# A change to a kernel

A Trainium2 kernel in Tile. Each change is traced through the code before it is run; then its result is given, and at the end why.

## The inputs

From the reference program:

~~~python
D_MODEL = 2048
BATCH = 1
SEQ = 512
DEPTH = 1
CHUNK = 64
N_META = 16
HEAD_DIM = 128
SB_HEADS = 8
FOX_HEADS = 8
SB_WIDTH = SB_HEADS * HEAD_DIM
FOX_WIDTH = FOX_HEADS * HEAD_DIM
MIX_WIDTH = SB_WIDTH + FOX_WIDTH
C_IN = 3 * SB_WIDTH + 4 * FOX_WIDTH + FOX_HEADS
Q_BLOCK = 128
PEER_HEADS = 8
PEER_TOPK = 16
N_KEYS = 128
N_EXPERTS = N_KEYS * N_KEYS
D_KEY = 256
PEER_BLOCK = 128
EPS = 1e-6
kernel_name = "hymba_sbfox_peer_block"
_drawn_inputs = setup_inputs
def setup_inputs(seed: int = 0) -> dict:
    key = jax.random.key(seed)
    ks = jax.random.split(key, 15)
    f32 = jnp.float32
    nrm = lambda k, shape, s: jax.random.normal(k, shape, f32) * s
    gain = lambda k, shape: 1.0 + 0.02 * jax.random.normal(k, shape, f32)
    return {
        "x": nrm(ks[0], (BATCH, SEQ, D_MODEL), 1.0),
        "meta_tokens": nrm(ks[1], (N_META, D_MODEL), 1.0),
        "norm_mix": gain(ks[2], (DEPTH, D_MODEL)),
        "w_in": nrm(ks[3], (DEPTH, D_MODEL, C_IN), D_MODEL ** -0.5),
        "b_forget": jax.random.uniform(ks[4], (DEPTH, FOX_HEADS), f32, 1.0, 4.0),
        "fox_q_gain": gain(ks[5], (DEPTH, HEAD_DIM)),
        "fox_k_gain": gain(ks[6], (DEPTH, HEAD_DIM)),
        "sb_out_gain": gain(ks[7], (DEPTH, SB_WIDTH)),
        "fox_out_gain": gain(ks[8], (DEPTH, FOX_WIDTH)),
        "w_out": nrm(ks[9], (DEPTH, MIX_WIDTH, D_MODEL), MIX_WIDTH ** -0.5),
        "norm_ffn": gain(ks[10], (DEPTH, D_MODEL)),
        "peer_w_query": nrm(ks[11], (DEPTH, D_MODEL, PEER_HEADS * D_KEY), D_MODEL ** -0.5),
        "peer_sub_keys": nrm(ks[12], (DEPTH, PEER_HEADS, 2, N_KEYS, D_KEY // 2), (D_KEY // 2) ** -0.5),
        "peer_u": nrm(ks[13], (DEPTH, N_EXPERTS, D_MODEL), D_MODEL ** -0.5),
        "peer_v": nrm(ks[14], (DEPTH, N_EXPERTS, D_MODEL), PEER_HEADS ** -0.5),
    }
def setup_inputs(seed=0):
    import zlib
    import numpy as np
    out = dict(_drawn_inputs(seed))
    spreads = {}
    factors = {'fox_q_gain': 4.804,
     'fox_k_gain': 4.974,
     'sb_out_gain': 8.268,
     'fox_out_gain': 15.421,
     'norm_ffn': 8.418}
    for name, (base, spread) in spreads.items():
        noise = np.random.default_rng([zlib.crc32(name.encode()), seed]).standard_normal(out[name].shape)
        drawn = base * np.exp(spread * noise) if base else spread * noise
        out[name] = __import__('jax').numpy.asarray(drawn.astype(out[name].dtype))
    for name, factor in factors.items():
        out[name] = (out[name] * factor).astype(out[name].dtype)
    return out
~~~

## The kernel

This version passes the check below. Parts that the changes do not touch are left out, as marked.

~~~python
import math
from contextlib import ExitStack
import concourse.bass as bass
import concourse.tile as tile
from concourse import mybir
from concourse.masks import make_identity
from concourse._compat import with_exitstack
F32 = mybir.dt.float32
F32R = mybir.dt.float32r
F16 = mybir.dt.float16
BF16 = mybir.dt.bfloat16
I32 = mybir.dt.int32
U32 = mybir.dt.uint32
AF = mybir.ActivationFunctionType
OP = mybir.AluOpType
AX = mybir.AxisListType
PSUM = bass.MemoryType.PSUM
DRAM = bass.MemoryType.DRAM
P = 128
T = 512
NM = 16
S = T + NM
D = 2048
KD = D // P
NH = 8
NTB = T // P
TOPK = 16
PH = 8
TD0 = 128
TD = T - TD0
# ... lines 31 to 40 stand in the diff
    def __init__(self):
        self.q = {}
    def add(self, lane, gen, wait, m=False):
        self.q.setdefault(lane, []).append([gen, wait, m])
    def busy(self, lane):
        return bool(self.q.get(lane))
    def _step(self, lane):
        t = self.q[lane][0]
        try:
            t[1], t[2] = next(t[0])
        except StopIteration:
            self.q[lane].pop(0)
            return True
        return False
    def piece(self):
        m_used = False
        for lane in list(self.q):
            if not self.q[lane]:
                continue
            if self.q[lane][0][1] > 0:
                self.q[lane][0][1] -= 1
            while self.q[lane]:
                t = self.q[lane][0]
                if t[1] > 0 or (t[2] and m_used):
# ... lines 65 to 70 stand in the diff
                if self.q[lane]:
                    self._step(lane)
@with_exitstack
def hymba_peer(ctx: ExitStack, tc: tile.TileContext, xT, w_in, w_fl, b_fg, g_mix, g_q, g_k, g_merge,
               w_out, g_ffn, w_q, keysT, uT, u, v, out, dbg=None):
    nc = tc.nc
    dbg = dbg or {}
    def pool(name, bufs=1, **kw):
        return tc.tile_pool(name=name, bufs=bufs, **kw)
    cst = ctx.enter_context(pool("cst"))
    wp = ctx.enter_context(pool("wp", 3))
    bigx = ExitStack()
    big = bigx.enter_context(pool("big", 16))
    scr = ctx.enter_context(pool("scr", 1, space=DRAM))
    psZ = ctx.enter_context(pool("psZ", 2, space=PSUM))
    g_scr = scr.tile([NGB, P, P, GB], F32, name="g_scr")
    a_scr = scr.tile([NPRE, P, TD], F32, name="a_scr")
    h_scr = scr.tile([T, D], F32, name="h_scr")
    nc.scalar.preload_act_table_set("natural_log_exp_and_others")
    ident = cst.tile([P, P], F32, name="ident")
# ... lines 91 to 97 left out
    ones = cst.tile([P, P], F32, name="ones")
# ... lines 99 to 133 left out
    gmix = cst.tile([P, KD], F32, name="gmix")
# ... lines 135 to 142 left out
    scale = 1.0 / math.sqrt(P)
    nc.vector.tensor_scalar(gqs, gq, scale, None, op0=OP.mult)
    gk = cst.tile([P, 1], F32, name="gk")
    nc.sync.dma_start(gk, g_k)
    bfg = cst.tile([NH, 1], F32, name="bfg")
    nc.sync.dma_start(bfg, b_fg)
    def rsqrt(pl, ss, n, shape, tag):
        def tl(n):
            if callable(pl):
                return pl(shape, F32, n + tag)
            return pl.tile(shape, F32, name=n + tag, tag=n, bufs=1)
        va = tl("rs_v")
        nc.scalar.activation(va, ss, AF.Identity, bias=eps[:shape[0]], scale=1.0 / n)
        y = tl("rs_y")
        t = tl("rs_t")
        nc.scalar.activation(t, va, AF.Ln)
        nc.scalar.activation(y, t, AF.Exp, scale=-0.5)
        nc.vector.tensor_tensor(t, y, y, op=OP.mult)
        nc.vector.scalar_tensor_tensor(t, va, -0.5, t, op0=OP.mult, op1=OP.mult)
        nc.vector.scalar_tensor_tensor(y, t, 1.5, y, op0=OP.add, op1=OP.mult)
        return y
    def split(hi, lo, src, lo_eng=None):
        nc.scalar.copy(hi, src)
        (lo_eng or nc.vector).tensor_tensor(lo, src, hi.bitcast(F32), op=OP.subtract)
    lanes = Lanes()
    PE = {mybir.EngineType.PE}
    psfx = ExitStack()
    mnx = ExitStack()
    mnx.enter_context(tc.manual_schedule(engines=PE))
    psF = psfx.enter_context(pool("psF", 1, space=PSUM))
    def pj(name):
        return psF.tile([P, 512], F32, name=name, tag="pj", bufs=4)
    def pmisc(name):
        return psF.tile([P, 512], F32, name=name, tag="m", bufs=1)
# ... lines 177 to 183 stand in the diff
                wl = wp.tile([P, 4, P], F32R, name=f"wl_{nm}_{hf}{qd}", tag="wl", bufs=3)
                split(wh, wl, wr[:, qd * 4:qd * 4 + 4, :], lo_eng)
                for kk in range(4):
                    k = hf * 8 + qd * 4 + kk
                    for n, (wt, ht) in enumerate(((wh, hh), (wh, hl), (wl, hh))):
                        for i, (lo, hi) in enumerate(ranges):
                            nc.tensor.matmul(ps[i][:, :hi - lo], wt[:, kk, :], ht[k][:, lo:hi],
                                             start=(k == 0 and n == 0), stop=(k == KD - 1 and n == 2))
                lanes.piece()
        return ps
# ... lines 194 to 229 stand in the diff
        with ExitStack() as actx:
            at = actx.enter_context(pool("at", 2))
# ... lines 232 to 251 stand in the diff
            nc.scalar.activation(fa_, fa_, AF.Ln, bias=1.0)
            nc.vector.scalar_tensor_tensor(fa_, fb_, 0.0, fa_, op0=OP.min, op1=OP.subtract)
            nc.vector.memset(fb_, 1.0)
            fc_ = raw.tile([NH, S], F32, name="fc", tag="raw")
            nc.vector.tensor_tensor_scan(fc_, fb_, fa_, 0.0, op0=OP.mult, op1=OP.add)
            fch = qk.tile([NH, S], F32R, name="fch")
            fcl = qk.tile([NH, S], F32R, name="fcl")
            split(fch, fcl, fc_)
            ssg = [raw.tile([P, T], F32, name=f"ssg{i}", tag="ssm", bufs=2) for i in range(2)]
            def qk_tiles(h):
                r = {}
                for nm, w in (("q", T), ("k", S)):
                    r[nm + "h"] = at.tile([P, w], F32R, name=f"{nm}h{h}", tag=nm + "h")
                    r[nm + "l"] = at.tile([P, w], F32R, name=f"{nm}l{h}", tag=nm + "l")
                return r
# ... lines 267 to 273 stand in the diff
                        nc.tensor.transpose(pm[:, b, :], vt[:, NM + b * P:NM + b * P + P], ident)
                    split(vh[:, :4, :], vl[:, :4, :], pm)
                    yield 1, True
                    pm = pmisc(f"pvm{c}")
                    nc.tensor.transpose(pm[:NM, :P], vt[:, :NM], ident)
# ... lines 279 to 284 stand in the diff
                r = raw.tile([P, T], F32, name=f"o{c}", tag="raw")
                raws[c] = r
                nc.scalar.copy(r, po)
                sg = ssg[c // 8]
                if c % 8 == 0:
                    nc.gpsimd.tensor_tensor(sg, r, r, op=OP.mult)
                else:
                    sq = t2([P, T], F32, f"osq{c}")
                    nc.gpsimd.tensor_tensor(sq, r, r, op=OP.mult)
                    nc.gpsimd.tensor_tensor(sg, sg, sq, op=OP.add)
            def pass3(ah, al, bh, bl):
                return ((ah, bh), (ah, bl), (al, bh))
            units = [(P, 512, [(2, 0, 256), (3, 256, 256)]), (P, 384, [(1, 0, 128)]),
                     (P, 512, [(0, 0, 0)]), (NM, 512, [(4, 0, 0)])]
            def sb_att(c, q, vh, vl):
# ... lines 300 to 325 left out
                def summ(ui):
# ... lines 327 to 340 left out
                    wt = t2([P, 512], F32, f"w{c}_{ui}")
                    nc.scalar.activation(wt[:rows, :w], z[:rows, :w], AF.Exp)
                    wh = t2([P, 512], F32R, f"wh{c}_{ui}")
                    wl = t2([P, 512], F32R, f"wl{c}_{ui}")
# ... lines 345 to 348 left out
                def av(ui):
                    rows, w, blks = units[ui]
                    if ui == 0:
                        po.append(psF.tile([P, 512], F32, name=f"po{c}", tag="o", bufs=1))
                    wh, wl = wts[ui]
                    for bi, (b, off, t0) in enumerate(blks):
                        n = T - t0
                        for pi, (vv, ww) in enumerate(pass3(vh[:rows, b, :], vl[:rows, b, :], wh, wl)):
# ... lines 357 to 361 left out
                yield 2, False
                summ(0)
                yield 1, False
                av(0)
                zmm(2)
                summ(1)
                yield 1, False
                av(1)
                zmm(3)
                yield 2, False
                summ(2)
# ... lines 373 to 391 stand in the diff
                lanes.add("att", sb_att(c, q, vh, vl), 1)
            def fox_norm(h, nm, ps, rng, gn, q):
                off = rng[0][0]
                xs = []
# ... lines 396 to 404 stand in the diff
                        w = hi - lo
                        x, sq = xs[i]
                        pm = pmisc(f"pn{nm}{h}{i}")
                        nc.tensor.matmul(pm[:, :w], ones, sq[:, :w], start=True, stop=True)
                        y = rsqrt(t2, pm[:, :w], P, [P, w], f"{nm}{h}{i}")
                        nc.vector.scalar_tensor_tensor(x[:, :w], x[:, :w], gn, y, op0=OP.mult, op1=OP.mult)
                        split(q[nm + "h"][:, lo - off:hi - off], q[nm + "l"][:, lo - off:hi - off], x[:, :w])
                        if i + 1 < len(rng):
                            yield 1, True
                return g()
            def fox_att(h, q, vh, vl):
                c = 8 + h
                pts = [[at.tile([P, T - b * P], F32R, name=f"p{x}{c}{b}", tag=f"p{x}{b}", bufs=1)
                        for b in range(4)] for x in "hl"]
                pmt = [t2([NM, T], F32R, f"pm{x}{c}") for x in "hl"]
                pns = {}
                def zmm(tb):
                    wd = NM + P * (tb + 1)
                    rngs = [(0, wd)] if wd <= 512 else [(0, 272), (272, wd)]
                    zs = []
                    for ri, (lo, hi) in enumerate(rngs):
# ... lines 426 to 433 left out
                        if hi == wd:
                            nc.tensor.matmul(z[:, hi - lo - P:hi - lo], identb, mfx, start=False, stop=True,
                                             skip_group_check=True)
                    mx = at.tile([P, 4], F32, name=f"mx{c}{tb}", tag="mx", bufs=4)
                    for ri, (lo, hi) in enumerate(rngs):
                        nc.vector.reduce_max(mx[:, ri:ri + 1], zs[ri][:, :hi - lo], axis=AX.X)
                    if len(rngs) == 2:
                        nc.vector.tensor_tensor(mx[:, 0:1], mx[:, 0:1], mx[:, 1:2], op=OP.max)
                    nc.vector.tensor_scalar(mx[:, 2:3], mx[:, 0:1], -1.0, None, op0=OP.mult)
                    sm = at.tile([P, 4], F32, name=f"sm{c}{tb}", tag="sm", bufs=4)
                    pn = pns[tb] = t2([P, S], F32, f"pn{c}{tb}")
                    for ri, (lo, hi) in enumerate(rngs):
                        nc.scalar.activation(pn[:, lo:hi], zs[ri][:, :hi - lo], AF.Exp, bias=mx[:, 2:3],
                                             accum_out=sm[:, ri:ri + 1])
                    if len(rngs) == 2:
                        nc.vector.tensor_tensor(sm[:, 0:1], sm[:, 0:1], sm[:, 1:2], op=OP.add)
                    nc.vector.reciprocal(sm[:, 2:3], sm[:, 0:1])
# ... lines 451 to 457 stand in the diff
                        o = (tb - b) * P
                        split(pts[0][b][:, o:o + P], pts[1][b][:, o:o + P], pm[:, b * P:b * P + P])
                zmm(0)
                zmm(1)
                yield 2, True
                tr(0)
                zmm(2)
                yield 1, True
                tr(1)
                yield 1, True
                tr(2)
# ... lines 469 to 480 stand in the diff
                    t0 = 0 if b == 4 else b * P
                    ph, pl_ = (pmt[0], pmt[1]) if b == 4 else (pts[0][b], pts[1][b])
                    for pi, (vv, ww) in enumerate(pass3(vh[:rows, b, :], vl[:rows, b, :], ph, pl_)):
                        f = b == 4 and pi == 0
                        nc.tensor.matmul(po[:, t0:], vv, ww, start=f, stop=True, skip_group_check=not f)
                finish_head(c, po)
            def fox_head(h):
                c = 8 + h
                q = qk_tiles(c)
                for nm, ct, rng, gn in (("q", 24 + h, QR, gqs), ("k", 32 + h, KV, gk)):
                    ps = project(w_in[ct], hh, hl, rng, f"f{nm}{h}")
                    lanes.add("misc", fox_norm(h, nm, ps, rng, gn, q), 1, True)
# ... lines 493 to 502 stand in the diff
            for h in range(NH):
                sb_head(h)
            for h in range(NH):
                fox_head(h)
            for h in range(4):
                gate(h, t2([P, T], F32, f"ge{h}"))
            lanes.drain()
        fcx.close()
        pr = ctx.enter_context(pool("pr", 1, side="right"))
        hbn = pr.tile([P, D], F32, name="hbn")
        acc = pr.tile([P, D], F32, name="acc")
        g0 = pr.tile([P, P], F32, name="g0")
        dots = pr.tile([P, PH, TOPK], F32, name="dots")
        coef = pr.tile([P, PH, TOPK], F32, name="coef")
        idx0 = pr.tile([P, P], I32, name="idx0")
        bh, bl = [], []
        with ExitStack() as mctx:
            mg = mctx.enter_context(pool("mg", 16))
            mt = mctx.enter_context(pool("mt", 2))
            mh, ml = [None] * KD, [None] * KD
            def merge(i):
                ps = psF.tile([P, 512], F32, name=f"pgs{i}", tag="o", bufs=1)
                nc.tensor.matmul(ps, ones, ssg[i], start=True, stop=True)
                rs = rsqrt(mt, ps, NH * P, [P, T], f"g{i}")
                for h in range(NH):
                    c = i * 8 + h
                    m = mt.tile([P, T], F32, name=f"mx{c}", tag="mx", bufs=2)
                    nc.vector.scalar_tensor_tensor(m, raws[c], gmer[:, c:c + 1], rs, op0=OP.mult, op1=OP.mult)
# ... lines 531 to 547 stand in the diff
                split(a, b, hg)
                bh.append(a)
                bl.append(b)
                if c == 0:
                    nc.gpsimd.tensor_tensor(ss2, r, r, op=OP.mult)
                else:
                    sq = mt.tile([P, T], F32, name=f"s2q{c}", tag="ge")
                    nc.gpsimd.tensor_tensor(sq, r, r, op=OP.mult)
                    nc.gpsimd.tensor_tensor(ss2, ss2, sq, op=OP.add)
                def g():
                    pm = pmisc(f"ph{c}")
                    for b in range(NTB):
                        nc.tensor.transpose(pm[:, b * P:b * P + P], r[:, b * P:b * P + P], ident)
                    hn = mt.tile([P, T], F32, name=f"hn{c}", tag="hn", bufs=1)
                    nc.scalar.copy(hn, pm)
                    nc.sync.dma_start(h_scr.rearrange("(b p) (c d) -> c p b d", p=P, d=P)[c],
                                      hn.rearrange("p (b d) -> p b d", d=P))
                    yield 1, True
                    pm = pmisc(f"phg{c}")
                    nc.tensor.transpose(pm[:, :P], hg[:, :P], ident)
                    nc.scalar.copy(hbn[:, c * P:c * P + P], pm[:, :P])
                lanes.add("misc", g(), 1, True)
            first = [project(w_out[c], mh, ml, [(0, T)], f"wo{c}", hfs=(0,)) for c in range(3)]
            for c in range(KD):
                ps = project(w_out[c], mh, ml, [(0, T)], f"wo{c}", ps=first[c] if c < 3 else None,
# ... lines 573 to 587 stand in the diff
        dl = [hbd.tile([P, TD], F32R, name=f"dl{k}") for k in range(KD)]
        rtx = ExitStack()
        rtp = rtx.enter_context(pool("rtp", 1, side="right"))
        rt = [rtp.tile([P, 4, P], F32, name=f"rt{b}") for b in range(NDB)]
        res = rtp.tile([P, NTB, 3, P], F32, name="res")
# ... lines 593 to 603 stand in the diff
                lists = [(b, p) for b in range(NTB) for p in range(2)]
                for b, p in lists:
                    nc.vector.max(v1[:, b, p, 0:8], sc[p][:, b, :])
                for b, p in lists:
                    nc.vector.max_index(i1[:, b, p, 0:8], v1[:, b, p, 0:8], sc[p][:, b, :])
                for b, p in lists:
                    nc.vector.match_replace(sc[p][:, b, :], v1[:, b, p, 0:8], sc[p][:, b, :], -3e38)
                for b, p in lists:
                    nc.vector.max(v1[:, b, p, 8:16], sc[p][:, b, :])
                for b, p in lists:
                    nc.vector.max_index(i1[:, b, p, 8:16], v1[:, b, p, 8:16], sc[p][:, b, :])
                cd = qp.tile([P, NTB, TOPK, TOPK], F32, name=f"cd_{h}", tag="cd", bufs=1)
                bv = qp.tile([P, NTB, TOPK], F32, name=f"bv_{h}", tag="bv")
                bj = qp.tile([P, NTB, TOPK], U32, name=f"bj_{h}", tag="bj")
                for b in range(NTB):
                    nc.vector.tensor_tensor(cd[:, b], v1[:, b, 0, :].unsqueeze(2).to_broadcast([P, TOPK, TOPK]),
                                            v1[:, b, 1, :].unsqueeze(1).to_broadcast([P, TOPK, TOPK]), op=OP.add)
                cf = [cd[:, b].rearrange("p a b -> p (a b)") for b in range(NTB)]
# ... lines 622 to 640 left out
                for p in range(2):
                    oh = qp.tile([P, NTB * TOPK, TOPK], F32, name=f"oh_{h}{p}", tag="oh")
                    nc.vector.tensor_tensor(oh, abf[:, p].unsqueeze(2).to_broadcast([P, NTB * TOPK, TOPK]),
                                            iota16.unsqueeze(1).to_broadcast([P, NTB * TOPK, TOPK]),
                                            op=OP.is_equal)
                    ohv = oh.rearrange("p (b k) m -> p b k m", b=NTB)
                    nc.gpsimd.tensor_tensor(ohv, ohv,
                                            i1f[:, :, p, :].unsqueeze(2).to_broadcast([P, NTB, TOPK, TOPK]),
                                            op=OP.mult)
                    nc.vector.reduce_sum(res[:, :, p, hs], ohv, axis=AX.X)
                gx = qp.tile([P, NTB, TOPK], F32, name=f"gx_{h}", tag="gx")
                nc.vector.tensor_tensor(gx, bv, bv[:, :, 0:1].to_broadcast([P, NTB, TOPK]), op=OP.subtract)
                nc.scalar.activation(gx, gx, AF.Exp)
                gs = qp.tile([P, 2, NTB], F32, name=f"gs_{h}", tag="gs")
                nc.vector.reduce_sum(gs[:, 0], gx, axis=AX.X)
                nc.vector.reciprocal(gs[:, 1], gs[:, 0])
                nc.vector.tensor_tensor(res[:, :, 2, hs], gx, gs[:, 1].unsqueeze(2).to_broadcast([P, NTB, TOPK]),
                                        op=OP.mult)
            def score(c, qt, key, scs):
                z = psZ.tile([P, 512], F32, name=f"zs{c}", tag="z")
# ... lines 661 to 667 stand in the diff
                return
                yield
            for h in range(PH):
                scs = []
                for p in range(2):
                    c = 2 * h + p
                    key = qp.tile([P, P], F32, name=f"key{c}", tag="key")
# ... lines 675 to 681 stand in the diff
    gt = ctx.enter_context(pool("gt", 2))
    def gather(tab, s, nm):
        r = gt.tile([P, D], F32, name=f"{nm}{s}", tag="gr")
        nc.gpsimd.indirect_dma_start(out=r, out_offset=None, in_=tab,
                                     in_offset=bass.IndirectOffsetOnAxis(ap=idx0[:, s:s + 1], axis=0))
        return r
    def dot(s):
        def f():
            r = gather(u, s, "gu")
            tc.keep_in_program_order(nc.vector.scalar_tensor_tensor(
                r, r, 1.0, hbn, op0=OP.mult, op1=OP.mult,
                accum_out=dots[:, s // TOPK, s % TOPK:s % TOPK + 1]))
        return f
    def act(h):
        def f():
            nc.scalar.activation(coef[:, h, :], dots[:, h, :], AF.Gelu)
            nc.vector.tensor_tensor(coef[:, h, :], coef[:, h, :], g0[:, h * TOPK:h * TOPK + TOPK],
                                    op=OP.mult)
        return f
    def axpy(s):
        def f():
            r = gather(v, s, "gv")
            tc.keep_in_program_order(nc.vector.scalar_tensor_tensor(
                acc, r, coef[:, s // TOPK, s % TOPK:s % TOPK + 1], acc, op0=OP.mult, op1=OP.add))
        return f
    work = []
    for h in range(PH):
        work += [dot(h * TOPK + i) for i in range(TOPK)]
        work.append(act(h))
        work += [axpy(h * TOPK + i) for i in range(TOPK)]
    nwork = len(work)
    done = [0, 0.0]
    def advance(n):
        done[1] += n
        want = min(nwork, int(nwork * done[1] / (0.985 * (2 * P + 2 * (P - NPRE)))))
        while done[0] < want:
# ... lines 718 to 723 stand in the diff
        g = dn.tile([P, TD], F32, name=f"ga{j}", tag="ga", bufs=4)
        nc.scalar.activation(g, ps[:, :TD], AF.Gelu)
        return g
    gpl = rtx.enter_context(pool("gpl", 1, side="right"))
    def slots():
        nc.vector.scalar_tensor_tensor(idx0, res[:, 0, 0, :], float(P), res[:, 0, 1, :],
                                       op0=OP.mult, op1=OP.add)
        nc.vector.tensor_copy(g0, res[:, 0, 2, :])
        for b in range(NDB):
            pm = pmisc(f"prt{b}")
            for j in range(3):
                nc.tensor.transpose(pm[:, j * P:j * P + P], res[:, b + 1, j, :], ident)
            nc.vector.tensor_copy(rt[b][:, 0:2, :].rearrange("p a b -> p (a b)"), pm[:, :2 * P])
            g16 = gpl.tile([P, P], F16, name=f"g16_{b}", tag="g16")
            nc.scalar.activation(g16, pm[:, 2 * P:3 * P], AF.Copy, scale=GSC)
            nc.vector.tensor_copy(rt[b][:, 2, :], g16)
            nc.vector.scalar_tensor_tensor(rt[b][:, 3, :], pm[:, 2 * P:3 * P], GSC, rt[b][:, 2, :],
                                           op0=OP.mult, op1=OP.subtract)
            yield 1, True
        for blk in range(NGB):
            st = gpl.tile([P, P, GB], F32, name=f"stg{blk}", tag="stg", bufs=2)
            for q4 in range(GB // 4):
# ... lines 746 to 756 left out
                yield 1, False
                pg = pj(f"pg{blk}_{q4}")
                for q, (oi, oj) in enumerate(ohs):
# ... lines 760 to 763 left out
                nc.scalar.activation(st.rearrange("p j t -> p t j")[:, q4 * 4:q4 * 4 + 4, :],
                                     pg.rearrange("p (t j) -> p t j", j=P), AF.Copy, scale=1.0 / GSC)
            nc.sync.dma_start(g_scr[blk], st)
    lanes.add("g", slots(), 13, True)
    for j in range(NPRE):
        nc.sync.dma_start(a_scr[j], dense_a(j))
    lanes.drain()
    mnx.close()
    rtx.close()
    psfx.close()
    psO = ctx.enter_context(pool("psO", 1, space=PSUM))
# ... lines 775 to 789 stand in the diff
        return ph, pl_
    def reload_p(j):
        g = dn.tile([P, TD], F32, name=f"gb{j}", tag="ga", bufs=4)
# ... lines 793 to 804 stand in the diff
        for n in range(2):
            vh, vl = vhl[n]
            for b in range(NDB):
                bs = slice(b * P, b * P + P)
                for pi, (a, w) in enumerate(((ph, vh), (ph, vl), (pl_, vh))):
                    nc.tensor.matmul(po[n][b], a[:, bs], w, start=(first and pi == 0), stop=(last and pi == 2))
        advance(1)
    pps = {}
    for j in range(LEAD):
        pps[j] = reload_p(j)
    for c in range(P // JC):
        for half in range(2):
            po = [[psO.tile([P, 512], F32, name=f"pv{c}{half}{n}{b}", tag=f"pv{n}{b}") for b in range(NDB)]
                  for n in range(2)]
            for jj in range(JC):
                if jj % 2 == 0:
                    ja = c * JC + half * 2 + jj // 2 + LEAD
                    if ja < NPRE:
                        pps[ja] = reload_p(ja)
                    elif ja < P:
                        pps[ja] = make_p(ja, dense_a(ja))
# ... lines 826 to 831 stand in the diff
                    nc.vector.tensor_tensor(a, a, po[n][b], op=OP.add)
                    if c == P // JC - 1:
                        lo = half * H + n * 512
                        nc.sync.dma_start(out[TD0 + b * P:TD0 + b * P + P, lo:lo + 512], a)
    while done[0] < nwork:
        work[done[0]]()
        done[0] += 1
    nc.sync.dma_start(out[:P, :], acc)
def arrays_of(i):
# ... lines 841 to 844 left out
    a["xT"] = c(x.T.reshape(KD, P, S).transpose(1, 0, 2))
    w = np.asarray(i["w_in"])[0]
    a["w_in"] = c(w[:, :56 * P].reshape(KD, P, 56, P).transpose(2, 1, 0, 3))
    a["w_fl"] = c(w[:, 56 * P:].reshape(KD, P, NH).transpose(1, 0, 2))
    a["b_fg"] = c(np.asarray(i["b_forget"])[0].reshape(NH, 1))
# ... lines 850 to 878 left out
~~~

## The check

Each version is built for the chip and then run in the instruction-level simulator with its race detector on. The run must end, and the outputs must be finite and agree with the reference within bounds. A version can fail by a data race, a semaphore race, a deadlock, NaN or inf, wrong values, a read of memory that it has not written, or a refusal by the build. The simulator fills memory that was never written with NaN and refuses most reads of bytes that still belong to an earlier tile. Tile gives a tile its slot at its first write; tiles of one tag take their slots in the order in which the code first writes them, while other ready work may be reordered; a deadlock over slots is found when the kernel is built.

## Change 1, to the kernel above

~~~diff
--- before.py
+++ after.py
@@ -31,10 +31,10 @@
 NDB = TD // P
 EPS = 1e-6
 NEG = -1e30
-GB = 64
+GB = 32
 NGB = TD // GB
 GSC = 2.0 ** 15
-NPRE = 28
+NPRE = 30
 JC = 4
 LEAD = 4
 class Lanes:
@@ -65,6 +65,9 @@
                     break
                 m_used = m_used or t[2]
                 self._step(lane)
+    def catch_up(self, lane, n):
+        while len(self.q.get(lane, ())) > n:
+            self._step(lane)
     def drain(self):
         while any(self.q.values()):
             for lane in list(self.q):
@@ -177,7 +180,7 @@
     def project(wsrc, hh, hl, ranges, nm, lo_eng=None, ps=None, hfs=(0, 1)):
         ps = ps or [pj(f"pj_{nm}_{i}") for i in range(len(ranges))]
         for hf in hfs:
-            wr = wp.tile([P, KD // 2, P], F32, name=f"wr_{nm}_{hf}", tag="wr", bufs=3)
+            wr = wp.tile([P, KD // 2, P], F32, name=f"wr_{nm}_{hf}", tag="wr", bufs=2)
             nc.sync.dma_start(wr, wsrc[:, hf * 8:hf * 8 + 8, :])
             for qd in range(2):
                 wh = wp.tile([P, 4, P], F32R, name=f"wh_{nm}_{hf}{qd}", tag="wh", bufs=3)
@@ -194,36 +197,6 @@
     with ExitStack() as fctx:
         rawx = ExitStack()
         raw = rawx.enter_context(pool("raw", 16))
-        hh, hl = [], []
-        with ExitStack() as nctx:
-            npl = nctx.enter_context(pool("npl", 1))
-            xr = []
-            ssq = npl.tile([P, S], F32, name="ssq")
-            for k in range(KD):
-                t = raw.tile([P, S], F32, name=f"xr{k}", tag="raw")
-                nc.sync.dma_start(t, xT[:, k, :])
-                xr.append(t)
-                if k == 0:
-                    nc.scalar.activation(ssq, t, AF.Square)
-                else:
-                    sq = npl.tile([P, S], F32, name=f"sq{k}", tag="sq", bufs=3)
-                    nc.scalar.activation(sq, t, AF.Square)
-                    nc.vector.tensor_tensor(ssq, ssq, sq, op=OP.add)
-            rstd = npl.tile([P, S], F32, name="rstd")
-            for i in range(2):
-                c = slice(i * 264, i * 264 + 264)
-                ps = pj(f"pss{i}")
-                nc.tensor.matmul(ps[:, :264], ones, ssq[:, c], start=True, stop=True)
-                y = rsqrt(npl, ps[:, :264], D, [P, 264], f"n{i}")
-                nc.vector.tensor_copy(rstd[:, c], y)
-            for k in range(KD):
-                h = npl.tile([P, S], F32, name=f"hx{k}", tag="hx", bufs=3)
-                nc.vector.scalar_tensor_tensor(h, xr[k], gmix[:, k:k + 1], rstd, op0=OP.mult, op1=OP.mult)
-                a = big.tile([P, S], F32R, name=f"hh{k}", tag="hh")
-                b = big.tile([P, S], F32R, name=f"hl{k}", tag="hl")
-                split(a, b, h)
-                hh.append(a)
-                hl.append(b)
         KV = [(0, 264), (264, 528)]
         QR = [(NM, S)]
         raws = [None] * 16
@@ -232,20 +205,55 @@
             qk = actx.enter_context(pool("qk", 1))
             def t2(shape, dtype, name):
                 return at.tile(shape, dtype, name=name, tag="t2", bufs=15)
+            hh, hl = [], []
             flr = raw.tile([P, KD, NH], F32, name="flr", tag="raw")
             nc.sync.dma_start(flr, w_fl)
             flh = raw.tile([P, KD, NH], F32R, name="flh", tag="raw")
             fll = raw.tile([P, KD, NH], F32R, name="fll", tag="raw")
             split(flh, fll, flr)
+            ssq = raw.tile([P, S], F32, name="ssq", tag="raw")
+            rstd = raw.tile([P, S], F32, name="rstd", tag="rstd", bufs=1)
             fps = [pj(f"pfl{i}") for i in range(2)]
+            q0 = pj("pq0")
+            wq0 = {}
             for k in range(KD):
-                for n, (wt, ht) in enumerate(((flh, hh), (flh, hl), (fll, hh))):
+                if k % 8 == 0:
+                    wr = wp.tile([P, KD // 2, P], F32, name=f"wr_q0_{k}", tag="wr", bufs=2)
+                x = raw.tile([P, S], F32, name=f"xr{k}", tag="raw")
+                nc.sync.dma_start(x, xT[:, k, :])
+                if k % 8 == 0:
+                    nc.sync.dma_start(wr, w_in[0][:, k:k + 8, :])
+                if k % 4 == 0:
+                    wh = wp.tile([P, 4, P], F32R, name=f"wh_q0_{k}", tag="wh", bufs=3)
+                    wl = wp.tile([P, 4, P], F32R, name=f"wl_q0_{k}", tag="wl", bufs=3)
+                    split(wh, wl, wr[:, k % 8:k % 8 + 4, :])
+                sq = t2([P, S], F32, f"sq{k}")
+                nc.scalar.activation(sq, x, AF.Square)
+                if k == 0:
+                    nc.gpsimd.tensor_copy(ssq, sq)
+                else:
+                    nc.gpsimd.tensor_tensor(ssq, ssq, sq, op=OP.add)
+                xg = t2([P, S], F32, f"xg{k}")
+                nc.vector.tensor_scalar(xg, x, gmix[:, k:k + 1], None, op0=OP.mult)
+                a = big.tile([P, S], F32R, name=f"hh{k}", tag="hh")
+                b = big.tile([P, S], F32R, name=f"hl{k}", tag="hl")
+                split(a, b, xg)
+                hh.append(a)
+                hl.append(b)
+                for n, (wt, ft, ht) in enumerate(((wh, flh, a), (wh, flh, b), (wl, fll, a))):
+                    se = dict(start=(k == 0 and n == 0), stop=(k == KD - 1 and n == 2))
+                    nc.tensor.matmul(q0, wt[:, k % 4, :], ht[:, NM:], **se)
                     for i, (lo, hi) in enumerate(KV):
-                        nc.tensor.matmul(fps[i][:NH, :264], wt[:, k, :], ht[k][:, lo:hi],
-                                         start=(k == 0 and n == 0), stop=(k == KD - 1 and n == 2))
+                        nc.tensor.matmul(fps[i][:NH, :264], ft[:, k, :], ht[:, lo:hi], **se)
+            for i, (lo, hi) in enumerate(KV):
+                pm = pmisc(f"pss{i}")
+                nc.tensor.matmul(pm[:, :264], ones, ssq[:, lo:hi], start=True, stop=True)
+                y = rsqrt(t2, pm[:, :264], D, [P, 264], f"n{i}")
+                nc.vector.tensor_copy(rstd[:, lo:hi], y)
             fb_ = raw.tile([NH, S], F32, name="fb", tag="raw")
             for i, (lo, hi) in enumerate(KV):
-                nc.scalar.activation(fb_[:, lo:hi], fps[i][:NH, :264], AF.Identity, bias=bfg)
+                nc.vector.tensor_tensor(fb_[:, lo:hi], fps[i][:NH, :264], rstd[:NH, lo:hi], op=OP.mult)
+            nc.scalar.activation(fb_, fb_, AF.Identity, bias=bfg)
             fa_ = raw.tile([NH, S], F32, name="fa", tag="raw")
             nc.scalar.activation(fa_, fb_, AF.Abs)
             nc.scalar.activation(fa_, fa_, AF.Exp, scale=-1.0)
@@ -267,7 +275,7 @@
             def v_natural(c, ps, vh, vl):
                 vt = t2([P, S], F32, f"vt{c}")
                 for i, (lo, hi) in enumerate(KV):
-                    nc.scalar.copy(vt[:, lo:hi], ps[i][:, :264])
+                    nc.vector.tensor_tensor(vt[:, lo:hi], ps[i][:, :264], rstd[:, lo:hi], op=OP.mult)
                 def g():
                     pm = pmisc(f"pv{c}").rearrange("p (b d) -> p b d", d=P)
                     for b in range(4):
@@ -279,6 +287,7 @@
                     split(vh[:NM, 4, :], vl[:NM, 4, :], pm[:NM, :P])
                 return g()
             def v_tiles(c):
+                lanes.catch_up("att", 1)
                 return (at.tile([P, 5, P], F32R, name=f"vh{c}", tag="vh"),
                         at.tile([P, 5, P], F32R, name=f"vl{c}", tag="vl"))
             def finish_head(c, po):
@@ -373,19 +382,21 @@
                 yield 1, False
                 av(2)
                 summ(3)
-                yield 1, False
+                yield 2, False
                 av(3)
                 finish_head(c, po[0])
             def sb_head(h):
                 c = h
                 q = qk_tiles(c)
-                ps = project(w_in[h], hh, hl, QR, f"sq{h}")
-                nc.scalar.activation(q["qh"], ps[0], AF.Copy, scale=scale)
-                nc.vector.scalar_tensor_tensor(q["ql"], ps[0], scale, q["qh"].bitcast(F32),
-                                               op0=OP.mult, op1=OP.subtract)
+                ps = project(w_in[h], hh, hl, QR, f"sq{h}") if h else [q0]
+                x = t2([P, T], F32, f"xq{c}")
+                nc.vector.scalar_tensor_tensor(x, ps[0], scale, rstd[:, NM:], op0=OP.mult, op1=OP.mult)
+                split(q["qh"], q["ql"], x)
                 ps = project(w_in[8 + h], hh, hl, KV, f"sk{h}")
+                x = t2([P, S], F32, f"xk{c}")
                 for i, (lo, hi) in enumerate(KV):
-                    split(q["kh"][:, lo:hi], q["kl"][:, lo:hi], ps[i][:, :264])
+                    nc.vector.tensor_tensor(x[:, lo:hi], ps[i][:, :264], rstd[:, lo:hi], op=OP.mult)
+                split(q["kh"], q["kl"], x)
                 ps = project(w_in[16 + h], hh, hl, KV, f"sv{h}")
                 vh, vl = v_tiles(c)
                 lanes.add("misc", v_natural(c, ps, vh, vl), 1, True)
@@ -396,9 +407,9 @@
                 for i, (lo, hi) in enumerate(rng):
                     w = hi - lo
                     x = t2([P, 512], F32, f"x{nm}{h}{i}")
-                    nc.scalar.copy(x[:, :w], ps[i][:, :w])
+                    nc.vector.tensor_tensor(x[:, :w], ps[i][:, :w], rstd[:, lo:hi], op=OP.mult)
                     sq = t2([P, 512], F32, f"xs{nm}{h}{i}")
-                    nc.scalar.activation(sq[:, :w], ps[i][:, :w], AF.Square)
+                    nc.scalar.activation(sq[:, :w], x[:, :w], AF.Square)
                     xs.append((x, sq))
                 def g():
                     for i, (lo, hi) in enumerate(rng):
@@ -451,7 +462,7 @@
                     nc.vector.tensor_scalar(pn[:, :wd], pn[:, :wd], sm[:, 2:3], None, op0=OP.mult)
                 def tr(tb):
                     pn = pns[tb]
-                    pm = pmisc(f"pt{c}{tb}")
+                    pm = pmisc(f"pt{c}{tb}") if tb < 3 else psZ.tile([P, 512], F32, name=f"pt{c}{tb}", tag="z")
                     for b in range(tb + 1):
                         nc.tensor.transpose(pm[:, b * P:b * P + P], pn[:, NM + b * P:NM + b * P + P], ident)
                     for b in range(tb + 1):
@@ -469,12 +480,11 @@
                 zmm(3)
                 yield 2, True
                 tr(3)
-                yield 1, True
                 pm = pmisc(f"ptm{c}")
                 for tb in range(NTB):
                     nc.tensor.transpose(pm[:NM, tb * P:tb * P + P], pns[tb][:, :NM], ident)
                 split(pmt[0], pmt[1], pm[:NM, :])
-                yield 1, False
+                yield 2, False
                 po = psF.tile([P, 512], F32, name=f"po{c}", tag="o", bufs=1)
                 for b in (4, 0, 1, 2, 3):
                     rows = NM if b == 4 else P
@@ -493,10 +503,11 @@
                 ps = project(w_in[40 + h], hh, hl, KV, f"fv{h}")
                 vh, vl = v_tiles(c)
                 lanes.add("misc", v_natural(c, ps, vh, vl), 1, True)
-                lanes.add("att", fox_att(h, q, vh, vl), 2)
+                lanes.add("att", fox_att(h, q, vh, vl), 1)
             def gate(h, ge):
                 ps = project(w_in[48 + h], hh, hl, QR, f"fg{h}")
-                nc.scalar.activation(ge, ps[0], AF.Exp, scale=-1.0)
+                nc.vector.tensor_tensor(ge, ps[0], rstd[:, NM:], op=OP.mult)
+                nc.scalar.activation(ge, ge, AF.Exp, scale=-1.0)
                 nc.vector.tensor_scalar(ge, ge, 1.0, None, op0=OP.add)
                 nc.vector.reciprocal(ge, ge)
                 nc.gpsimd.tensor_tensor(raws[8 + h], raws[8 + h], ge, op=OP.mult)
@@ -531,17 +542,20 @@
                     mh[c] = mg.tile([P, T], F32R, name=f"mh{c}", tag="mh")
                     ml[c] = raw.tile([P, T], F32R, name=f"ml{c}", tag="raw")
                     split(mh[c], ml[c], m)
-            merge(0)
+                    yield 1, False
+            lanes.add("mrg", merge(0), 0)
             for h in range(4, NH):
                 gate(h, mt.tile([P, T], F32, name=f"ge{h}", tag="ge"))
-            merge(1)
+            lanes.drain()
+            for _ in merge(1):
+                pass
             ss2 = mt.tile([P, T], F32, name="ss2", bufs=1)
             def residual(c, ps):
                 x = mt.tile([P, T], F32, name=f"xres{c}", tag="mx", bufs=2)
                 nc.sync.dma_start(x, xT[:, c, NM:])
                 r = mt.tile([P, T], F32, name=f"h2_{c}", tag="h2")
                 nc.vector.tensor_tensor(r, ps[0], x, op=OP.add)
-                hg = mt.tile([P, T], F32, name=f"hg{c}", tag="hg")
+                hg = mt.tile([P, T], F32, name=f"hg{c}", tag="hg", bufs=1)
                 nc.vector.tensor_scalar(hg, r, gffn[:, c:c + 1], None, op0=OP.mult)
                 a = big.tile([P, T], F32R, name=f"bh{c}", tag="hh")
                 b = big.tile([P, T], F32R, name=f"bl{c}", tag="hl")
@@ -573,15 +587,8 @@
                              hfs=(1,) if c < 3 else (0, 1))
                 residual(c, ps)
             lanes.drain()
-            ps = psF.tile([P, 512], F32, name="ps2", tag="o", bufs=1)
-            nc.tensor.matmul(ps, ones, ss2, start=True, stop=True)
-            rsf = pr.tile([P, T], F32, name="rsf")
-            nc.vector.tensor_copy(rsf, rsqrt(mt, ps, D, [P, T], "f"))
-            pm = pmisc("prs")
-            nc.tensor.transpose(pm[:, :P], rsf[:, :P], ident)
-            rcol = pr.tile([P, 1], F32, name="rcol")
-            nc.vector.tensor_copy(rcol, pm[:, :1])
-            nc.scalar.activation(hbn, hbn, AF.Copy, scale=rcol)
+            ssf = pr.tile([P, T], F32, name="ssf")
+            nc.gpsimd.tensor_copy(ssf, ss2)
         rawx.close()
         hbd = ctx.enter_context(pool("hbd", 1, side="right"))
         dh = [hbd.tile([P, TD], F32R, name=f"dh{k}") for k in range(KD)]
@@ -593,11 +600,25 @@
         nc.sync.dma_start(acc, h_scr[:P, :])
         with ExitStack() as qctx:
             qp = qctx.enter_context(pool("qp", 2))
-            for k in range(KD):
-                x = qp.tile([P, TD], F32, name=f"hd{k}", tag="hd")
-                nc.gpsimd.tensor_tensor(x, bh[k][:, TD0:].bitcast(F32), bl[k][:, TD0:].bitcast(F32), op=OP.add)
-                nc.gpsimd.tensor_tensor(x, x, rsf[:, TD0:], op=OP.mult)
-                split(dh[k], dl[k], x, nc.gpsimd)
+            rcol = qp.tile([P, NTB], F32, name="rcol", bufs=1)
+            def norm2():
+                ps = psF.tile([P, 512], F32, name="ps2", tag="o", bufs=1)
+                nc.tensor.matmul(ps, ones, ssf, start=True, stop=True)
+                rsf = rsqrt(qp, ps, D, [P, T], "f")
+                yield 2, True
+                pm = pmisc("prs").rearrange("p (b t) -> p b t", t=P)
+                for b in range(NTB):
+                    nc.tensor.transpose(pm[:, b, :], rsf[:, b * P:b * P + P], ident)
+                nc.vector.tensor_copy(rcol, pm[:, :, 0])
+                nc.scalar.activation(hbn, hbn, AF.Copy, scale=rcol[:, 0:1])
+                for k in range(KD):
+                    yield 3, False
+                    x = qp.tile([P, TD], F32, name=f"hd{k}", tag="hd")
+                    nc.gpsimd.tensor_tensor(x, bh[k][:, TD0:].bitcast(F32), bl[k][:, TD0:].bitcast(F32),
+                                            op=OP.add)
+                    nc.gpsimd.tensor_tensor(x, x, rsf[:, TD0:], op=OP.mult)
+                    split(dh[k], dl[k], x, nc.gpsimd)
+            lanes.add("nrm", norm2(), 1)
             def topk(h, sc):
                 v1 = qp.tile([P, NTB, 2, TOPK], F32, name=f"v1_{h}", tag="v1")
                 i1 = qp.tile([P, NTB, 2, TOPK], U32, name=f"i1_{h}", tag="i1")
@@ -661,7 +682,8 @@
                 for b in range(NTB):
                     nc.tensor.matmul(z[:, b * P:b * P + P], qt[:, b * P:b * P + P], key, start=True, stop=True)
                 sc = qp.tile([P, NTB, P], F32, name=f"sc{c}", tag="sc", bufs=3)
-                nc.scalar.copy(sc, z.rearrange("p (b n) -> p b n", n=P))
+                for b in range(NTB):
+                    nc.scalar.activation(sc[:, b, :], z[:, b * P:b * P + P], AF.Copy, scale=rcol[:, b:b + 1])
                 scs.append(sc)
                 if len(scs) == 2:
                     topk(c // 2, scs)
@@ -675,7 +697,7 @@
                     nc.sync.dma_start(key, keysT[:, c, :])
                     ps = project(w_q[c], bh, bl, [(0, T)], f"wq{c}", nc.gpsimd)
                     qt = qp.tile([P, T], F32, name=f"qt{c}", tag="qt")
-                    nc.vector.tensor_tensor(qt, ps[0], rsf, op=OP.mult)
+                    nc.scalar.copy(qt, ps[0])
                     lanes.add("misc", score(c, qt, key, scs), 1)
             lanes.drain()
     bigx.close()
@@ -718,6 +740,7 @@
             work[done[0]]()
             done[0] += 1
     dn = ctx.enter_context(pool("dn", 1))
+    vs = ctx.enter_context(pool("vs", 2))
     def dense_a(j):
         ps = psZ.tile([P, 512], F32, name=f"pa{j}", tag="z")
         project(uT[j], dh, dl, [(0, TD)], f"u{j}", nc.gpsimd, ps=[ps])
@@ -775,15 +798,13 @@
     vp = ctx.enter_context(pool("vp", 2, side="right"))
     H = D // 2
     accd = [vp.tile([P, D], F32, name=f"accd{b}", bufs=1) for b in range(NDB)]
-    for b in range(NDB):
-        nc.sync.dma_start(accd[b], h_scr[TD0 + b * P:TD0 + b * P + P, :])
     gts = {}
     def make_p(j, g):
-        if j % 2 == 0:
-            gts[0] = vp.tile([P, NGB, 2, GB], F32, name=f"g2_{j}", tag="g2")
-            nc.sync.dma_start(gts[0], g_scr.rearrange("b i j t -> i b j t")[:, :, j:j + 2, :])
+        if j % 4 == 0:
+            gts[0] = vs.tile([P, NGB, 4, GB], F32, name=f"g4_{j}", tag="g4")
+            nc.sync.dma_start(gts[0], g_scr.rearrange("b i j t -> i b j t")[:, :, j:j + 4, :])
         gv = g.rearrange("p (b t) -> p b t", t=GB)
-        nc.vector.tensor_tensor(gv, gv, gts[0][:, :, j % 2, :], op=OP.mult)
+        nc.vector.tensor_tensor(gv, gv, gts[0][:, :, j % 4, :], op=OP.mult)
         ph = vp.tile([P, TD], F32R, name=f"ph{j}", tag="ph", bufs=LEAD + JC)
         pl_ = vp.tile([P, TD], F32R, name=f"pl{j}", tag="pl", bufs=LEAD + JC)
         split(ph, pl_, g)
@@ -793,12 +814,12 @@
         nc.sync.dma_start(g, a_scr[j])
         return make_p(j, g)
     def mm_v(j, half, pp, po, first, last):
-        vr = vp.tile([P, H], F32, name=f"vr{half}_{j}", tag="vr")
+        vr = vs.tile([P, H], F32, name=f"vr{half}_{j}", tag="vr")
         nc.sync.dma_start(vr, v.rearrange("(i j) d -> j i d", j=P)[j][:, half * H:half * H + H])
         vhl = []
         for n in range(2):
-            vh = vp.tile([P, 512], F32R, name=f"vh{half}{n}_{j}", tag="vh", bufs=3)
-            vl = vp.tile([P, 512], F32R, name=f"vl{half}{n}_{j}", tag="vl", bufs=3)
+            vh = vs.tile([P, 512], F32R, name=f"vh{half}{n}_{j}", tag="vh", bufs=3)
+            vl = vs.tile([P, 512], F32R, name=f"vl{half}{n}_{j}", tag="vl", bufs=3)
             split(vh, vl, vr[:, n * 512:n * 512 + 512], nc.gpsimd if j + LEAD < NPRE else None)
             vhl.append((vh, vl))
         ph, pl_ = pp
@@ -826,6 +847,9 @@
                         advance(2)
                 j = c * JC + jj
                 mm_v(j, half, pps[j], po, jj == 0, jj == JC - 1)
+            if c == 0 and half == 0:
+                for b in range(NDB):
+                    nc.sync.dma_start(accd[b], h_scr[TD0 + b * P:TD0 + b * P + P, :])
             for n in range(2):
                 for b in range(NDB):
                     a = accd[b][:, half * H + n * 512:half * H + n * 512 + 512]
~~~

### Trace

1. Hunks in order.
 - Constants: `GB` 64→32, so `NGB` = 384/32 = 12. `NPRE` 28→30. `catch_up` is new.
 - `project`: tag `wr` goes from 3 to 2 slots.
 - The input norm block and pool `npl` go. A fused loop over k writes `hh`/`hl` unnormalised, accumulates `q0` and `fps`, and builds `ssq` in `raw`; `rstd`, in `raw` too, is computed after the loop.
 - v, q, k, fox and gate outputs are multiplied by `rstd`. `v_tiles` calls `catch_up`. The yields of both attentions change, and `tr(3)` uses psZ.
 - `merge` becomes a generator, and `hg` gets 1 slot.
 - `rsf` is replaced by `ssf` plus lane `nrm`, and `rcol` becomes [P,4]. `sc` is scaled by `rcol`, and `qt` is a plain copy.
 - Pool `vs` is new, with tags g4, vr, vh, vl. The `accd` load moves.

2. Fused loop. k=0 writes `wr`, x0, `wh` from `wr[:, 0:4]`, then `sq`, `xg`, a, b. k=4 takes `wr[:, 4:8]`; k=8 takes a new `wr` from `w_in[0][:, 8:16]`; k=15 uses `wt[:, 3, :]`. `q0` reads `ht[:, NM:]`, 512 columns, one bank. Start is at k=0,n=0 and stop at k=15,n=2, each group in its own `pj` bank. `ssq` is first written by `tensor_copy` at k=0, before any read, and GpSimd touches only SBUF there.

3. Is the algebra preserved? `rstd` depends on the column only, so it commutes with the projection over features. q: `scalar_tensor_tensor(x, ps[0], scale, rstd[:, NM:])`, 512 wide on both sides. k and v use `rstd[:, lo:hi]`, 264 wide. The forget bias comes after the product, as it must, and the gate product comes before Exp. Each of these has one PSUM input and one SBUF input, legal for VectorE.

4. PSUM: psF holds 4+1+1 banks and psZ 2, eight in all. `fps` takes two `pj` and `q0` a third. Could head 0's k projection, needing two more, wait for ever? It takes the fourth bank and then that of `fps[0]`, released by the `fb_` product. That product needs `rstd`, hence the `pss` matmuls, which precede the projection in PE order. No cycle.

5. Lanes, stickbreaking heads: a head has 3·4 = 12 pieces, except head 0, which takes `q0` from the fused loop and has 8. `sb_att` waits 1, then 2,1,1,2,1,2 = 10 pieces, never with m. It ends before `v_tiles(c+1)`. `v_natural` finishes at piece 2, and `av(0)` comes at piece 4, so `vh` is written first.

6. Fox heads: start at piece 1, `tr(0)` at 3, `tr(1)` at 4. At 5 the q norm holds m, so `tr(2)` and `zmm(3)` come at 6, `tr(3)` and `ptm` at 8, the output at 10. Two-slot `qh`, `kh`, `vh` therefore never need a third tile. `tr(3)` asks psZ for a slot that the two z tiles of `zmm(3)` release after their Exp, before the transposes in need of `pn`. At most 6 t2 tiles belong to fox attention, plus 7 in the k norm, so 13 of 15. In the stickbreaking part xq and xk add one short-lived tile each; its other t2 tiles are partly left out.

7. `merge(0)` in lane `mrg`: `lanes.drain()` before `mctx` has finished all heads, so `raws[0:8]` and `ssg[0]` are complete. It ends at piece 8 or so of 16, and the drain precedes `merge(1)`, so one-slot `rs_y` is not shared by two live tiles. `ml[c]` takes the raw slot that `raws[c]` gives up. `rstd` is in `raw`, still open for gates 4 to 7.

8. `hg` with one slot: the second step of `g` reads `hg[:, :P]`. Projections for c=1,2 have only `hfs=(1,)`, two pieces. Piece 1 runs the first part, piece 2 the second, so hg_c is read before `residual(c+1)` writes. Exactly enough; from c=3 there are four pieces.

9. `nrm` lane: is `rcol` written before `score` reads it? Piece 1 of `project(w_q[0])` runs the matmul and rsqrt, yielding 2; piece 3 writes `rcol`. `score` 0 is added after piece 4 and runs at piece 5. `misc` is empty at piece 3, so m is free. The sixteen `dh` steps end about piece 51 of 64; the drain closes the rest before `bigx.close()`. `rcol[:, b]` is the value at each token of block b, and z has tokens on its partitions, so scaling matches the old `qt * rsf`. `hbn` is complete after the earlier drain.

10. Space. In the attention and merge phases `wr` drops 4096 B, `rstd` adds 2112, `hg` drops 2048: both shrink. Query phase in bytes: big 67584, wp 20480, pr 20480, hbd 49152, rtp 12288, sum 169984. Printed `qp` tags: hd 3072, v1 1024, i1 1024, cd 4096, bv 512, bj 512, oh 8192, gx 512, gs 64, sc 6144, key 1024, qt 4096, rs 6144, rcol 32 (padded), sum 36448. Total 206432 of about 212,800, leaving about 6,400 for `cst` and the left-out `qp` tiles. The passing merge phase held 209952 before constants, so the constants alive then fit in about 2,900. About 3500 B remain for `abf`, `i1f` and their kin, at 1024 B each with two slots. The net growth over the passing query phase is 6144−4096 = 2048 B. The total cannot be closed from printed lines; it probably fits.

11. Dense phase: `stg` falls from 65536 to 32768 B, `vs` adds 12288+8192+12288 = 32768. The final phase is wp 20480, pr 20480, hbd 49152, gt 16384, dn 6144, vs 32768, vp 49152 = 194560. Room remains.

12. `g4`: `make_p` runs for j = 0..3, then 4,5 (half 0), 6,7 (half 1), ascending, so each group of four reloads at j%4==0. The last is 124:128, in bounds. `slots` makes 12·8 = 96 inner steps as 6·16 did; its token indexing is in left-out lines. `accd` is loaded after the first matmul group and before the first `tensor_tensor(a, a, ...)`; half 1 and later c use the same tiles. `pps` is filled LEAD ahead in either branch.

13. Weighing: orders between engines come from tracked accesses, and every new name has its writer traced first. The riskiest new access is `score` reading `rcol`, closed by `yield 2, True` landing at piece 3 against the score at piece 5. What remains is the space of the query phase and the left-out GB lines. The forecast is a pass, with refusal for space as the chief alternative.

Verdict before the run: it passes the check (chance of passing: 82 in 100).

### Result

The version passed the check.

## Why change 1 passed

A near version deadlocked:

~~~text
DeadlockException: Deadlock detected!
Tile vh14_7531 (needed by I-7564, InstTensorCopy from kernel.py::165) is waiting for a slot of tag 'vh' of pool 'at' (bufs=2); all of that tag's slots are held by vh12_6557, vh13_7038.
Tile wr_fv7_0_7853 (needed by I-7854, InstDMACopy from kernel.py::181) is waiting for a slot of tag 'wr' of pool 'wp' (bufs=2); all of that tag's slots are held by wr_fk7_0_7654, wr_fk7_1_7766.
Tile pvm14_7582 (needed by I-7583, InstMatmult from kernel.py::283) is waiting for a slot of tag 'm' of pool 'psF' (bufs=1); all of that tag's slots are held by pv14_7559.
[cut]
~~~

From that version to this one:

~~~diff
--- before.py
+++ after.py
@@ -66,4 +66,7 @@
                 m_used = m_used or t[2]
                 self._step(lane)
+    def catch_up(self, lane, n):
+        while len(self.q.get(lane, ())) > n:
+            self._step(lane)
     def drain(self):
         while any(self.q.values()):
@@ -285,4 +288,5 @@
                 return g()
             def v_tiles(c):
+                lanes.catch_up("att", 1)
                 return (at.tile([P, 5, P], F32R, name=f"vh{c}", tag="vh"),
                         at.tile([P, 5, P], F32R, name=f"vl{c}", tag="vl"))
@@ -459,5 +463,5 @@
                 def tr(tb):
                     pn = pns[tb]
-                    pm = pmisc(f"pt{c}{tb}")
+                    pm = pmisc(f"pt{c}{tb}") if tb < 3 else psZ.tile([P, 512], F32, name=f"pt{c}{tb}", tag="z")
                     for b in range(tb + 1):
                         nc.tensor.transpose(pm[:, b * P:b * P + P], pn[:, NM + b * P:NM + b * P + P], ident)
@@ -477,10 +481,9 @@
                 yield 2, True
                 tr(3)
-                yield 2, True
                 pm = pmisc(f"ptm{c}")
                 for tb in range(NTB):
                     nc.tensor.transpose(pm[:NM, tb * P:tb * P + P], pns[tb][:, :NM], ident)
                 split(pmt[0], pmt[1], pm[:NM, :])
-                yield 1, False
+                yield 2, False
                 po = psF.tile([P, 512], F32, name=f"po{c}", tag="o", bufs=1)
                 for b in (4, 0, 1, 2, 3):
@@ -501,5 +504,5 @@
                 vh, vl = v_tiles(c)
                 lanes.add("misc", v_natural(c, ps, vh, vl), 1, True)
-                lanes.add("att", fox_att(h, q, vh, vl), 2)
+                lanes.add("att", fox_att(h, q, vh, vl), 1)
             def gate(h, ge):
                 ps = project(w_in[48 + h], hh, hl, QR, f"fg{h}")
~~~

The weak point is the two-slot `vh` in the fox heads. PE is under `manual_schedule`, so it issues in traced order. `v_natural(c)` must therefore be traced after head c-2 has finished its value matmuls.

The near version had wait 2 and an extra `yield 2, True` before `ptm`. By count, head 8's attention ended on piece 16 of 12, and the lag moved on to later heads. Attention 11 ended exactly on piece 12 of head 13. Attention 12 then started on piece 2 of head 14 and had still not reached `ptm` at piece 12. So `v_natural(14)` came first: `pv14` waits for its split into `vh14`, `vh14` waits for `vh12`, and `vh12` waits for matmuls traced behind `pvm14`. The message names `vh14`, `vh12` and `pvm14`.

Here `fox_att(h, q, vh, vl), 1` and the merged `tr(3)`/`ptm` step end attention on piece 10. `lanes.catch_up("att", 1)` also guarantees that attention c-2 is fully traced before `v_tiles(c)` returns. By count it never has to act in this version. Either guard alone: not run. The rule comes from the code and the message. `psZ` for `pt` likely only avoids a stall on the single `m` bank.

On a chip. No chip run of this version is shown, and a pass in the simulator leaves that open.

The trace in hindsight. The forecast was right. Step 6 decided it: fox attention runs on pieces 1, 3, 4, 6, 8 and 10, recounted, inside 12. It covers the tag that deadlocked nearby, though the trace never tests `catch_up` and step 13 ranks `rcol` as the riskiest access instead. Step 8 (two pieces for `hg`) and step 9 (`rcol` at piece 3, score at 5, last `dh` at 51) recount correctly. Step 10's 206432 and 209952 bytes also recount. Its fit rested on left-out `qp` tiles and constants, and step 12 left the token indexing of the `GB` lines open; the pass settles both for the checker. Step 6's t2 count and psZ release lean partly on left-out lines.

To carry over. When interleaved generators share a two-slot tag with PE held to program order, count the pieces per head with every `m` conflict, and carry any lag over several heads: a one-head overrun may deadlock only several heads later. Check what bounds the backlog before the next tile of that tag is written.
